# A change to a kernel

A Trainium2 kernel in raw Bass. Each change is traced through the code before it is run; then its result is given, and at the end why.

## The inputs

From the reference program:

~~~python
D_MODEL = 1024
BATCH = 1
SEQ = 512
DEPTH = 1
DEC_BATCH = 1
DEC_SEQ = 32
PAST_LEN = 128
CHUNK = 64
CONV_WIDTH = 31
D_CONV = D_MODEL
D_GMLP = D_MODEL
GMLP_CHUNK = 128
GMLP_GROUPS = 8
GMLP_GROUP_DIM = D_GMLP // GMLP_GROUPS
N_GROUPS = 4
EXPERTS_PER_GROUP = 8
N_EXPERTS = N_GROUPS * EXPERTS_PER_GROUP
TOP_K = 2
D_EXPERT = D_MODEL // 4
D_IN = 2 * D_CONV + 2 * D_GMLP + 2 * D_MODEL
EPS = 1e-6
kernel_name = "hybrid_conv_gmlp_hmoe_stream_step"
_drawn_inputs = setup_inputs
def setup_inputs(seed: int = 0) -> dict:
    key = jax.random.key(seed)
    ks = jax.random.split(key, 40)
    f32 = jnp.float32
    nrm = lambda k, shape, s: jax.random.normal(k, shape, f32) * s
    L = DEPTH
    return {
        "x_prompt": nrm(ks[0], (BATCH, SEQ, D_MODEL), 1.0),
        "x_sample": nrm(ks[1], (DEC_BATCH, DEC_SEQ, D_MODEL), 1.0),
        "cache_conv": nrm(ks[2], (L, DEC_BATCH, CONV_WIDTH - 1, D_CONV), 1.0),
        "c_prompt": nrm(ks[3], (BATCH, D_MODEL), 1.0),
        "c_sample": nrm(ks[4], (DEC_BATCH, D_MODEL), 1.0),
        "w_ada": nrm(ks[5], (L, D_MODEL, 6 * D_MODEL), 0.5 * D_MODEL ** -0.5),
        "b_ada": nrm(ks[6], (L, 6 * D_MODEL), 0.02),
        "g_norm1": 1.0 + nrm(ks[7], (L, D_MODEL), 0.02),
        "g_norm2": 1.0 + nrm(ks[8], (L, D_MODEL), 0.02),
        "w_in": nrm(ks[9], (L, D_MODEL, D_IN), D_MODEL ** -0.5),
        "b_in": nrm(ks[10], (L, D_IN), 0.02),
        "conv_w": nrm(ks[11], (L, CONV_WIDTH, D_CONV), CONV_WIDTH ** -0.5),
        "conv_b": nrm(ks[12], (L, D_CONV), 0.02),
        "ln_g": 1.0 + nrm(ks[13], (L, D_CONV), 0.02),
        "ln_b": nrm(ks[14], (L, D_CONV), 0.02),
        "w_a": nrm(ks[15], (L, D_CONV, D_MODEL), D_CONV ** -0.5),
        "v_ln_g": 1.0 + nrm(ks[16], (L, D_GMLP), 0.02),
        "v_ln_b": nrm(ks[17], (L, D_GMLP), 0.02),
        "w_s": nrm(ks[18], (L, GMLP_GROUPS, GMLP_CHUNK, GMLP_CHUNK), GMLP_CHUNK ** -0.5),
        "b_s": 1.0 + nrm(ks[19], (L, GMLP_GROUPS, GMLP_CHUNK), 0.1),
        "w_b": nrm(ks[20], (L, D_GMLP, D_MODEL), D_GMLP ** -0.5),
        "w_o": nrm(ks[21], (L, D_MODEL, D_MODEL), D_MODEL ** -0.5),
        "w_rg": nrm(ks[22], (L, D_MODEL, N_GROUPS), D_MODEL ** -0.5),
        "b_rg": nrm(ks[23], (L, N_GROUPS), 0.01),
        "w_re": nrm(ks[24], (L, D_MODEL, N_EXPERTS), D_MODEL ** -0.5),
        "b_re": nrm(ks[25], (L, N_EXPERTS), 0.01),
        "w_gate": nrm(ks[26], (L, N_EXPERTS, D_MODEL, D_EXPERT), D_MODEL ** -0.5),
        "w_up": nrm(ks[27], (L, N_EXPERTS, D_MODEL, D_EXPERT), D_MODEL ** -0.5),
        "w_down": nrm(ks[28], (L, N_EXPERTS, D_EXPERT, D_MODEL), D_EXPERT ** -0.5),
        "g_final": 1.0 + nrm(ks[29], (D_MODEL,), 0.02),
        "w_ada_f": nrm(ks[30], (D_MODEL, 2 * D_MODEL), 0.5 * D_MODEL ** -0.5),
        "b_ada_f": nrm(ks[31], (2 * D_MODEL,), 0.02),
    }
def setup_inputs(seed=0):
    import zlib
    import numpy as np
    out = dict(_drawn_inputs(seed))
    spreads = {}
    factors = {'g_norm2': 5.136,
     'b_in': 2.748,
     'conv_b': 8.0,
     'ln_g': 8.0,
     'ln_b': 8.0,
     'v_ln_g': 2.842,
     'v_ln_b': 2.873,
     'b_s': 4.05,
     'b_rg': 8.0,
     'b_re': 8.0,
     'g_final': 8.306,
     'b_ada_f': 2.812}
    for name, (base, spread) in spreads.items():
        noise = np.random.default_rng([zlib.crc32(name.encode()), seed]).standard_normal(out[name].shape)
        drawn = base * np.exp(spread * noise) if base else spread * noise
        out[name] = __import__('jax').numpy.asarray(drawn.astype(out[name].dtype))
    for name, factor in factors.items():
        out[name] = (out[name] * factor).astype(out[name].dtype)
    return out
~~~

## The kernel

This version passes the check below. Parts that the changes do not touch are left out, as marked.

~~~python
from contextlib import ExitStack
import numpy as np
import concourse.bass as bass
from concourse import mybir
F32 = mybir.dt.float32
I32 = mybir.dt.int32
U32 = mybir.dt.uint32
ALU = mybir.AluOpType
ACT = mybir.ActivationFunctionType
AX = mybir.AxisListType.X
ds = bass.ds
P = 128
D = 1024
KT = D // P
NPROMPT, NSAMPLE = 512, 32
T = NPROMPT + NSAMPLE
TT = 5
WIDTH = [P, P, P, P, NSAMPLE]
H = T // 2
# ... lines 20 to 22 left out
CONV = FULL - HIST
# ... lines 24 to 28 left out
SLOTS = 128
# ... lines 30 to 32 left out
STEPS = T // SLOTS
NLOG = NG + NE
BLK = 512
NMOD = 8 * D
O_X, O_H, O_A, O_C, O_S, O_U, O_V, O_W = 0, 5120, 9472, 14304, 18896, 23248, 27600, 32720
# ... lines 38 to 40 left out
def build(nc, a, y_out, hist_p_out, hist_s_out, v_out):
    with ExitStack() as ctx:
        def sb(name, shape, dt=F32):
            return ctx.enter_context(nc.sbuf_tensor(name, shape, dt))
        def sem(name):
            return ctx.enter_context(nc.semaphore(name))
        PS = ctx.enter_context(nc.psum_tensor("PS", [P, 8, 512], F32))
        arena = sb("arena", [P, ARENA])
        def view(at, *dims):
            n = 1
            for d in dims:
                n *= d
            v = arena[:, at:at + n]
            if len(dims) == 2:
                v = v.rearrange("p (a b) -> p a b", b=dims[1])
            if len(dims) == 3:
                v = v.rearrange("p (a b c) -> p a b c", b=dims[1], c=dims[2])
            return v
        x = view(O_X, TT, D)
        hT = view(O_H, KT, T)
        aF = view(O_A, KT, FULL)
        cv = view(O_C, KT, CONV)
        aT = view(O_S, KT, T)
        uT = view(O_U, KT, T)
        v = view(O_V, TT, D)
        mT = view(O_V, KT, T)
# ... lines 67 to 72 stand in the diff
        wsR = view(O_S + 3072, KT, P)
        VR = view(O_U + 2048, 3, P)
        W1 = [view(at, KT, BLK) for at in (O_V, O_C, O_W, O_W + 4096)]
        mod1 = view(O_S, 4 * BLK)
        WG = [view(O_A + 6144 * s, KT, DE) for s in range(2)]
        WU = [view(O_A + 6144 * s + 2048, KT, DE) for s in range(2)]
        WD = [view(O_A + 6144 * s + 4096, 2, D) for s in range(2)]
        g1b = [view(O_U, D), view(O_U + 1024, D)]
        a2b = [view(O_U + 2048, D), view(O_U + 3072, D)]
        sh2b = [view(O_H + 2048, D), view(O_H + 3072, D)]
        gn2b = view(O_A + 12288, D)
        h2 = view(O_H, 2, D)
        G = view(O_V, 2, D)
# ... lines 86 to 92 left out
        afb = [view(O_W + 2048, D), view(O_W + 3072, D)]
        shfb = [view(O_W + 4096, D), view(O_W + 5120, D)]
        gfb = view(O_W + 6144, D)
        at_w = [O_W]
        def table(*dims):
            n = 1
            for d in dims:
                n *= d
            r = view(at_w[0], *dims)
            at_w[0] += n
            return r
        ident = sb("ident", [P, P])
        meanm = sb("meanm", [P, P])
# ... lines 106 to 115 stand in the diff
        mg, sqj = tmp2[:, 0, 0:D], tmp2[:, 1, 0:D]
        rstdc = sb("rstdc", [P, CONV])
        VT = sb("VT", [P, 360])
        S1 = sb("S1", [P, 2, KT])
        c16 = sb("c16", [16, P])
        cT = sb("cT", [P, 2, KT])
        brow = sb("brow", [2, 2, BLK])
        mrow = sb("mrow", [2, 2, BLK])
        ss = sb("ss", [P, 8])
        sd = sb("sd", [P, 8])
        rs = sb("rs", [P, 8])
        vsd = sb("vsd", [P, 8])
        bn = sb("bn", [P, 2, 6])
# ... lines 129 to 133 left out
        wslot = sb("wslot", [SLOTS, TILES])
        over_expert = sb("over_expert", [1, OVER + 1], I32)
        gidx = [sb(f"gidx{b}", [SLOTS, 1], U32) for b in range(2)]
        sidx = [sb(f"sidx{b}", [SLOTS, 1], U32) for b in range(2)]
        COL_CB, COL_BIN, COL_LG, COL_LB, COL_G1, COL_MOD = 248, 256, 304, 312, 320, 328
        mod = nc.dram_tensor("mod", (2, NMOD), F32, kind="Internal").ap()
        h2d = nc.dram_tensor("h2d", (T, D), F32, kind="Internal").ap()
        pairs = nc.dram_tensor("pairs", (2 * T, D), F32, kind="Internal").ap()
        consts = sem("consts")
        c_in, x_in, vec_in, bc_in, rt_in = (sem(n) for n in ("c_in", "x_in", "vec_in", "bc_in", "rt_in"))
        ws_in, cache_in, ws_masked = sem("ws_in"), sem("cache_in"), sem("ws_masked")
        c_silu, x_sq, x_sd = sem("c_silu"), sem("x_sq"), sem("x_sd")
        start_ps, start_dr, xn_ready = sem("start_ps"), sem("start_dr"), sem("xn_ready")
# ... lines 147 to 155 stand in the diff
        ws_ps, ws_copied = sem("ws_ps"), sem("ws_copied")
        dve_step = sem("dve_step")
        act_step = sem("act_step")
        aF_written, conv_step = sem("aF_written"), sem("conv_step")
        hist_ps, hist_copied, hist_stored = sem("hist_ps"), sem("hist_copied"), sem("hist_stored")
        v_ps, v_biased, v_gelu, v_norm, v_stored = (sem(n) for n in ("v_ps", "v_biased", "v_gelu", "v_norm", "v_stored"))
        mix_ps, dve_drained, stat_ps = sem("mix_ps"), sem("dve_drained"), sem("stat_ps")
        centred, squared, c_std, c_normed, a_ready = (sem(n) for n in ("centred", "squared", "c_std", "c_normed", "a_ready"))
        merged, mix_added, gated, v_var, v_sd = (sem(n) for n in ("merged", "mix_added", "gated", "v_var", "v_sd"))
        o_ps, o_drained = sem("o_ps"), sem("o_drained")
        mb_in, mb2_in = sem("mb_in"), sem("mb2_in")
        x1_ready, x1_sd, h2_ready, h2_ps, h2_copied = (sem(n) for n in ("x1_ready", "x1_sd", "h2_ready", "h2_ps", "h2_copied"))
        h2_stored = [sem("h2_stored0"), sem("h2_stored1")]
        log_ps, log_ready, e_ready, oh_ready, rank_ps, tab_ready, tab_ps = (sem(n) for n in ("log_ps", "log_ready", "e_ready", "oh_ready", "rank_ps", "tab_ready", "tab_ps"))
        routed = sem("routed")
        gu_full = [sem("gu_full0"), sem("gu_full1")]
        wd_full = [sem("wd_full0"), sem("wd_full1")]
        g_idx, s_idx = sem("g_idx"), sem("s_idx")
        gathered = [sem("gathered0"), sem("gathered1")]
        scattered = [sem("scattered0"), sem("scattered1")]
        t_ps, hg_ready, gu_done, sil_ready, he_ready, he_ps, het_ready, down_done = (sem(n) for n in ("t_ps", "hg_ready", "gu_done", "sil_ready", "he_ready", "he_ps", "het_ready", "down_done"))
        experts_done = sem("experts_done")
        y_act, y_dve = sem("y_act"), sem("y_dve")
        fin_in, pair_in = sem("fin_in"), [sem(f"pair_in{t}") for t in range(TT)]
        f_sum, f_sd, f_out, f_stored = (sem(n) for n in ("f_sum", "f_sd", "f_out", "f_stored"))
# ... lines 181 to 205 left out
        q8 = table(2 * TT, STEPS)
# ... lines 207 to 209 left out
        tile = table(2, TT)
        off = table(2, TT)
        TOH = table(2 * TT, TILES)
        FOH = table(2 * TT, SLOTS)
        R = table(2 * TT, 3 * TILES)
        un = table(TILES)
# ... lines 216 to 222 stand in the diff
        def col(i, c):
            return slice(c, c + 1) if i is None else ds(i + c, 1)
        def tiles(eng, first, last, step):
            with eng.Fori(0, (last + 1 - first) // 2) as half:
                i = half * 2
                for m in range(2):
                    step(i, first + m, (first + m + 1) % 2)
        def some_overflow(eng):
            n = eng.value_load(over_expert[0:1, OVER:OVER + 1], min_val=0, max_val=OVER)
# ... lines 232 to 239 stand in the diff
        w_a = a["w_a"][0].rearrange("(k p) n -> p k n", p=P)
        w_b = a["w_b"][0].rearrange("(k p) n -> p k n", p=P)
        w_o = a["w_o"][0].rearrange("(k p) n -> p k n", p=P)
# ... lines 243 to 248 stand in the diff
                sp.dma_start(W1[n], w_ada[:, :, n * BLK:(n + 1) * BLK]).then_inc(ada1_in[n], 16)
                if n == 0:
                    for t in range(4):
                        sp.dma_start(x[:, t, :], a["x_prompt"][0, t * P:(t + 1) * P, :]).then_inc(x_in, 16)
                    sp.dma_start(x[0:NSAMPLE, 4, :], a["x_sample"][0]).then_inc(x_in, 16)
                    sp.dma_start(mod1[0:2, :], a["b_ada"][:, 0:4 * BLK].to_broadcast([2, 4 * BLK])).then_inc(ada1_bias_in, 16)
            def pair_loads(base, left, left0, right, right0):
                with sp.Fori(0, 8 // 2) as half:
                    i = half * 2
                    for b in range(2):
                        c_left, c_right = sp.snap(i * P + (left0 + b * P)), sp.snap(i * P + (right0 + b * P))
                        sp.wait_ge(w_used, i + (base + b - 1))
                        sp.sem_inc(loads_begun)
                        sp.dma_start(WP[b][:, 0], left[:, :, ds(c_left, P)]).then_inc(w_full[b], 16)
                        sp.dma_start(WP[b][:, 1], right[:, :, ds(c_right, P)]).then_inc(w_full[b], 16)
            pair_loads(U_A, w_in, 0, w_in, D)
            with sp.Fori(0, 4 // 2) as half:
                i = half * 2
                for b in range(2):
                    sp.wait_ge(w_used, i + (U_U + b - 1))
                    sp.sem_inc(loads_begun)
                    for m in range(2):
                        sp.dma_start(WP[b][:, m], w_in[:, :, ds(i * (2 * P) + (2 * D + (2 * b + m) * P), P)]).then_inc(w_full[b], 16)
            def halves(base, src, col0):
                for b in range(2):
                    sp.wait_ge(w_used, base + b - 1)
# ... lines 275 to 295 stand in the diff
            def mod_vec(n, rows, s):
                return mod[s:s + 1, n * D:(n + 1) * D].to_broadcast([rows, D])
            for p in range(2):
                sp.wait_ge(mod_stored[p], 16 * 6)
            sp.wait_ge(w_used, U_YB + 8)
            for s, rows in ((0, P), (1, NSAMPLE)):
                sp.dma_start(g1b[s][0:rows, :], mod_vec(2, rows, s)).then_inc(mb_in, 16)
                sp.dma_start(a2b[s][0:rows, :], mod_vec(4, rows, s)).then_inc(mb_in, 16)
            sp.wait_ge(w_used, U_YA + 8)
            sp.dma_start(gn2b, a["g_norm2"].to_broadcast([P, D])).then_inc(mb2_in, 16)
            for s, rows in ((0, P), (1, NSAMPLE)):
                sp.dma_start(sh2b[s][0:rows, :], mod_vec(3, rows, s)).then_inc(mb2_in, 16)
            sp.wait_ge(a_ready, 2 * KT)
            sp.wait_ge(hist_ps, 2)
            def load_gu(i, t, b, e=None):
                e = col(i, t - 1) if e is None else e
                if t >= 3:
                    sp.wait_ge(gu_done, cnt(i, t, 1, -2))
                    sp.sem_inc(loads_begun)
                sp.dma_start(WG[b].rearrange("p k n -> p (k n)"), w_gate[e].rearrange("o p n -> (o p) n")).then_inc(gu_full[b], 16)
                sp.dma_start(WU[b].rearrange("p k n -> p (k n)"), w_up[e].rearrange("o p n -> (o p) n")).then_inc(gu_full[b], 16)
            def load_d(i, t, b, e=None):
                e = col(i, t - 1) if e is None else e
                if t >= 3:
                    sp.wait_ge(down_done, cnt(i, t, 1, -2))
                    sp.sem_inc(loads_begun)
# ... lines 322 to 343 left out
            sp.dma_start(gfb, a["g_final"].rearrange("(o n) -> o n", o=1).to_broadcast([P, D])).then_inc(fin_in, 16)
# ... lines 345 to 363 left out
        def _(pe):
            def product(bank, tile_w, act):
                for k in range(KT):
                    for h in range(2):
                        last = pe.matmul(PS[:, bank + h, 0:H], tile_w[:, k, :], act[:, k, h * H:(h + 1) * H],
                                         start=(k == 0), stop=(k == KT - 1))
                return last
            def ada(b):
                for k in range(KT):
                    last = pe.matmul(PS[0:2, 4 * b, :], cT[:, :, k], W[b][:, k, :], start=(k == 0), stop=(k == KT - 1))
                return last
            pe.wait_ge(consts, NCONST)
            pe.wait_ge(c_silu, 1)
            pe.transpose(PS[:, 0, 0:16], c16[:, :], ident[0:16, 0:16]).then_inc(start_ps, 1)
            def ada1(n):
# ... lines 379 to 382 left out
                last.then_inc(w_used, 1)
# ... lines 384 to 414 left out
            for h in range(KT):
                last = pe.transpose(PS[:, 6 + h // 4, (h % 4) * P:(h % 4 + 1) * P], wsR[:, h, :], ident[:, :])
            last.then_inc(ws_ps, 1)
            pe.wait_ge(ada1_ready, 4)
            for n in range(2 * KT):
                last = pe.transpose(PS[:, 3, 2 * n:2 * n + 2], mod1[0:2, n * P:(n + 1) * P], ident[0:2, 0:2])
# ... lines 421 to 437 stand in the diff
                    pe.wait_ge(w_full[b], i * 16 + 32 * (U_U // 2 - 1))
                    pe.wait_ge(act_drained, i + (Q_U + b - 1))
                    for m in range(2):
                        last = product(4 * b + 2 * m, WP[b][:, m], hT)
                    last.then_inc(w_used, 1)
            def histories(first):
                for j in range(KT):
                    last = pe.transpose(PS[0:HIST, 6 + j // 4, (j % 4) * P:(j % 4 + 1) * P], aF[:, j, first:first + HIST], ident[:, :])
                last.then_inc(hist_ps, 1)
            pe.wait_ge(act_drained, Q_U + 4)
            pe.wait_ge(aF_written, 4 + 2 * KT)
            histories(NPROMPT)
            full(pe, U_V)
# ... lines 451 to 461 left out
            last.then_inc(w_used, 2)
# ... lines 463 to 465 left out
            for h in range(KT):
                b = h % 2
                if h >= 2:
                    pe.wait_ge(dve_drained, h - 1)
# ... lines 470 to 473 left out
            def over_features(bank, src):
                for j in range(KT):
                    for h in range(2):
                        last = pe.matmul(PS[:, bank + h, 0:CH], meanm[:, :], src[:, j, h * CH:(h + 1) * CH],
                                         start=(j == 0), stop=(j == KT - 1))
                last.then_inc(stat_ps, 1)
# ... lines 480 to 502 stand in the diff
                if t == 4:
                    pe.wait_ge(o_drained, 2)
                for hf in range(2):
                    for k in range(KT):
                        last = pe.matmul(PS[0:WIDTH[t], (2 * t + hf) % 8, :], mT[:, k, t * P:t * P + WIDTH[t]], W[hf][:, k, :],
                                         start=(k == 0), stop=(k == KT - 1))
                    if t < 4 or hf == 0:
                        last.then_inc(o_ps, 1)
                    else:
                        last.then_inc(w_used, 2)
# ... lines 513 to 545 left out
            def turn_rows(i, t, b):
                pe.wait_ge(gathered[b], cnt(i, t, 8, 8 * (1 - b)))
                pe.sem_inc(turns_begun)
                if t >= 2:
                    pe.wait_ge(hg_ready, cnt(i, t, 2, -2))
# ... lines 551 to 596 left out
        def _(act):
# ... lines 598 to 627 left out
            act.dma_start(brb[:, 0:NG], a["b_rg"].to_broadcast([P, NG])).then_inc(rt_in, 16)
            act.dma_start(brb[:, NG:NLOG], a["b_re"].to_broadcast([P, NE])).then_inc(rt_in, 16)
            act.wait_ge(ws_ps, 1)
            act.activation(wsT[:, :, :].rearrange("p h t -> p (h t)"), PS[:, 6:8, :].rearrange("p b c -> p (b c)"), ACT.Copy).then_inc(ws_copied, 1)
            act.wait_ge(s1_ready, 1)
            for j in range(1, KT, 2):
                for s, (c0, c1) in enumerate(((0, NPROMPT), (NPROMPT, T))):
                    act.activation(hT[:, j, c0:c1], hT[:, j, c0:c1], ACT.Identity, scale=S1[:, s, j:j + 1],
                                   bias=VT[:, COL_MOD + 2 * j + s:COL_MOD + 2 * j + s + 1]).then_inc(h_ready, 1)
            act.sem_inc(act_drained, Q_A)
            def two(ap):
                return ap.rearrange("p (h t) -> p h t", h=2)
            def tile_of(buf, j, c0, n):
                return buf[:, ds(j, 1), c0:c0 + n].rearrange("p o t -> p (o t)")
            with act.Fori(0, KT // 2) as half:
                i = half * 2
                for b in range(2):
                    act.wait_ge(w_used, i + (U_A + b + 1))
                    act.wait_ge(aF_written, i * 2 + (2 + 2 * b))
                    act.activation(two(tmp[:, b, 0:T]), PS[:, 4 * b:4 * b + 2, 0:H], ACT.Identity, bias=VT[:, ds(i + (COL_BIN + b), 1)])
                    act.activation(two(tmp[:, 2 + b, 0:T]), PS[:, 4 * b + 2:4 * b + 4, 0:H], ACT.Sigmoid,
                                   bias=VT[:, ds(i + (COL_BIN + KT + b), 1)]).then_inc(act_drained, 1)
            for n in range(4):
                b = n % 2
                act.wait_ge(w_used, U_U + n + 1)
                for m in range(2):
                    j = 2 * n + m
                    last = act.activation(two(uT[:, j, :]), PS[:, 4 * b + 2 * m:4 * b + 2 * m + 2, 0:H], ACT.Gelu_apprx_tanh,
                                          bias=VT[:, COL_BIN + 2 * KT + j:COL_BIN + 2 * KT + j + 1])
                last.then_inc(act_drained, 1)
            def store_history(n, dst):
                act.wait_ge(hist_ps, n + 1)
                act.activation(histR[0:HIST, n, :], PS[0:HIST, 6:8, :].rearrange("p b c -> p (b c)"), ACT.Copy).then_inc(hist_copied, 1)
                act.wait_ge(hist_copied, n + 1)
                act.dma_start(dst, histR[0:HIST, n, :]).then_inc(hist_stored, 16)
            def v_deviation(t):
                act.wait_ge(v_var, t + 1)
                dev_col = vsd[0:WIDTH[t], t:t + 1]
                act.activation(dev_col, dev_col, ACT.Sqrt, bias=eps[0:WIDTH[t], :]).then_inc(v_sd, 1)
            store_history(0, hist_p_out)
            for t in range(TT):
                for hf in range(2):
                    act.wait_ge(v_biased, 2 * t + hf + 1)
                    vh = v[0:WIDTH[t], t, hf * 512:(hf + 1) * 512]
                    act.activation(vh, vh, ACT.Gelu_apprx_tanh).then_inc(v_gelu, 1)
                if t:
# ... lines 674 to 688 stand in the diff
            with act.Fori(0, KT) as j:
                act.wait_ge(c_normed, j + 1)
# ... lines 691 to 704 stand in the diff
                act.activation(h2T[:, :, t * P:t * P + w],
                               PS[:, H2_BANK[t]:H2_BANK[t] + 2, :].rearrange("p b (j c) -> p (b j) c", c=P)[:, :, 0:w],
                               ACT.Copy).then_inc(h2_copied, 1)
            def deviation(t, done, summed, signal, scratch):
                w = WIDTH[t]
                act.wait_ge(summed, t + 1)
                act.activation(scratch[0:w, :], x[0:w, t, :], ACT.Square, accum_out=ss[0:w, t:t + 1]).then_inc(act_step, 1)
                act.wait_ge(act_step, done + t + 1)
                act.activation(sd[0:w, t:t + 1], ss[0:w, t:t + 1], ACT.Sqrt, bias=eps[0:w, :], scale=1.0 / D).then_inc(signal, 1)
# ... lines 714 to 722 left out
            def take_rows(i, t, b):
                act.wait_ge(t_ps, cnt(i, t))
                act.activation(hG[:, b, 0:512], PS[:, 0, :], ACT.Copy).then_inc(hg_ready, 1)
            def swish_gate(i, t):
                act.wait_ge(gu_done, cnt(i, t))
                act.activation(sil, PS[:, 2, 0:DE], ACT.Silu).then_inc(sil_ready, 1)
            def weigh(i, t, b):
                act.wait_ge(down_done, cnt(i, t))
                if t >= 3:
                    act.wait_ge(scattered[b], cnt(i, t, 8, -8 * (1 + b)))
                act.activation(Y[:, b, 0:512], PS[:, 4 + 2 * b, :], ACT.Copy, scale=wslot[:, col(i, t - 1)]).then_inc(y_act, 1)
# ... lines 734 to 754 left out
        def _(dve):
            steps_done = [0]
            def then(ins):
                steps_done[0] += 1
                ins.then_inc(dve_step, 1)
                dve.wait_ge(dve_step, steps_done[0])
            def rows_of(banks, w):
                return banks.rearrange("p b (j c) -> p (b j) c", c=P)[:, :, 0:w]
            def two(ap):
                return ap.rearrange("p (h t) -> p h t", h=2)
# ... lines 765 to 781 left out
            def add_ada1(n):
                cols = slice(n * BLK, (n + 1) * BLK)
# ... lines 784 to 821 left out
            with dve.Fori(0, KT // 2) as half:
                i = half * 2
                dve.wait_ge(aF_written, i * 2 + 8)
                for k in range(TAPS):
                    for b in range(2):
                        acc, src = tile_of(cv, i + b, 0, CONV), tile_of(aF, i + b, k, CONV)
                        tap = VT[:, ds(i + (k * KT + b), 1)]
                        if k == 0:
                            dve.tensor_scalar(acc, src, tap, VT[:, ds(i + (COL_CB + b), 1)], ALU.mult, ALU.add).then_inc(conv_step, 1)
                        else:
                            dve.wait_ge(conv_step, i * TAPS + (2 * (k - 1) + b + 1))
                            dve.scalar_tensor_tensor(out=acc, in0=src, scalar=tap, in1=acc, op0=ALU.mult, op1=ALU.add).then_inc(conv_step, 1)
            def normalise_v(t):
# ... lines 835 to 845 left out
                dve.tensor_tensor(vt, vt, vbb[0:w, :], ALU.add).then_inc(v_norm, 1)
            dve.wait_ge(bc_in, 64)
            for t in range(TT):
                w = WIDTH[t]
                for hf in range(2):
# ... lines 851 to 853 left out
                    else:
                        dve.wait_ge(w_used, U_V + 2)
                    cols = slice(hf * 512, (hf + 1) * 512)
                    dve.tensor_tensor(v[0:w, t, cols], PS[0:w, g % 6, :], bvb[0:w, cols], ALU.add).then_inc(v_biased, 1)
# ... lines 858 to 860 left out
            for h in range(KT):
                b = h % 2
                dve.wait_ge(mix_ps, h + 1)
                if h >= 2:
                    dve.wait_ge(gated, h - 1)
                dve.tensor_tensor(tmp[:, b, 0:NPROMPT].rearrange("p (c t) -> p c t", t=P),
                                  PS[:, 2 * b, :].rearrange("p (c t) -> p c t", t=P),
                                  bsb[:, h:h + 1, :].to_broadcast([P, 4, P]), ALU.add).then_inc(mix_added, 1)
                dve.tensor_tensor(tmp[:, b, NPROMPT:T], PS[:, 2 * b + 1, 0:NSAMPLE], bsb[:, h, 0:NSAMPLE], ALU.add).then_inc(dve_drained, 1)
                dve.wait_ge(mix_added, h + 1)
                dve.wait_ge(dve_drained, h + 1)
                dve.tensor_tensor(uT[:, h, :], uT[:, h, :], tmp[:, b, 0:T], ALU.mult).then_inc(gated, 1)
            dve.wait_ge(stat_ps, 1)
            for j in range(KT):
# ... lines 875 to 899 stand in the diff
                then(dve.scalar_tensor_tensor(out=a2b[s][0:rows, :], in0=a2b[s][0:rows, :], scalar=1.0, in1=gn2b[0:rows, :],
                                              op0=ALU.add, op1=ALU.mult))
            for t in range(TT):
                w, s = WIDTH[t], t // 4
                for hf in range(2):
                    if t < 4 or hf == 0:
                        dve.wait_ge(o_ps, 2 * t + hf + 1)
                    else:
                        dve.wait_ge(w_used, U_O + 2)
                    cols = slice(hf * 512, (hf + 1) * 512)
                    dve.tensor_tensor(mg[0:w, cols], PS[0:w, (2 * t + hf) % 8, :], g1b[s][0:w, cols], ALU.mult).then_inc(o_drained, 1)
                dve.wait_ge(o_drained, 2 * t + 2)
                dve.tensor_tensor(x[0:w, t, :], x[0:w, t, :], mg[0:w, :], ALU.add).then_inc(x1_ready, 1)
# ... lines 913 to 920 left out
                dve.tensor_tensor(h2[0:w, t % 2, :], h2[0:w, t % 2, :], sh2b[s][0:w, :], ALU.add).then_inc(h2_ready, 1)
# ... lines 922 to 999 left out
            for k in range(2):
                then(dve.tensor_scalar(pid[:, k, :], tokid[:, :], 1.0, float(k * T + 1), ALU.mult, ALU.add))
                half = slice(k * TT, (k + 1) * TT)
# ... lines 1003 to 1020 left out
            def take_hidden(i, t):
                dve.wait_ge(he_ps, cnt(i, t))
                dve.tensor_copy(heT.rearrange("p k s -> p (k s)"), PS[:, 3, 0:2 * SLOTS]).then_inc(het_ready, 1)
            def weigh(i, t, b):
                dve.wait_ge(down_done, cnt(i, t))
                if t >= 3:
                    dve.wait_ge(scattered[b], cnt(i, t, 8, -8 * (1 + b)))
                dve.tensor_scalar(Y[:, b, 512:1024], PS[:, 5 + 2 * b, :], wslot[:, col(i, t - 1)], None, ALU.mult).then_inc(y_dve, 1)
# ... lines 1029 to 1052 left out
            def finish(t):
# ... lines 1054 to 1056 left out
                then(dve.reciprocal(rs[0:w, t:t + 1], sd[0:w, t:t + 1]))
                then(dve.scalar_tensor_tensor(out=o, in0=x[0:w, t, :], scalar=rs[0:w, t:t + 1], in1=afb[s][0:w, :],
                                              op0=ALU.mult, op1=ALU.mult))
                dve.tensor_tensor(o, o, shfb[s][0:w, :], ALU.add).then_inc(f_out, 1)
            for t in range(TT):
                w, s = WIDTH[t], t // 4
                o = pair_rows[0][0:w, t, :]
                dve.wait_ge(pair_in[t], 32)
                then(dve.tensor_tensor(o, o, pair_rows[1][0:w, t, :], ALU.add))
                then(dve.tensor_tensor(o, o, g2b[s][0:w, :], ALU.mult))
                dve.tensor_tensor(x[0:w, t, :], x[0:w, t, :], o, ALU.add).then_inc(f_sum, 1)
                if t:
                    finish(t - 1)
# ... lines 1070 to 1079 stand in the diff
                               pattern=[[1, P]], channel_multiplier=-1).then_inc(consts, 1)
            pool.affine_select(out=valid[:, :], in_=valid[:, :], compare_op=ALU.is_gt, fill=0.0, base=T,
                               pattern=[[-P, TT]], channel_multiplier=-1).then_inc(consts, 1)
            pool.iota(iotaI[:, :], pattern=[[1, SLOTS]], base=0, channel_multiplier=0).then_inc(consts, 1)
            pool.iota(tokidI[:, :], pattern=[[P, TT]], base=0, channel_multiplier=1).then_inc(consts, 1)
            pool.memset(meanm[:, :], 1.0 / D).then_inc(consts, 1)
            pool.memset(ones[:, :], 1.0).then_inc(consts, 1)
            pool.memset(eps[:, :], EPS).then_inc(consts, 1)
            pool.memset(ss[:, :], 1.0).then_inc(consts, 1)
            for m in range(STEPS):
                pool.memset(steps[:, m:m + 1], float(SLOTS * (m + 1))).then_inc(consts, 1)
            pool.memset(aF[:, :, 0:HIST], 0.0).then_inc(aF_written, 4)
            pool.wait_ge(ws_in, 16)
# ... lines 1093 to 1104 stand in the diff
                    pool.wait_ge(act_drained, i + (Q_A + b + 1))
                    for at, n, first in ((HIST, NPROMPT, 0), (2 * HIST + NPROMPT, NSAMPLE, NPROMPT)):
                        pool.tensor_tensor(aF[:, ds(i + b, 1), at:at + n].rearrange("p o t -> p (o t)"), tmp[:, b, first:first + n],
                                           tmp[:, 2 + b, first:first + n], ALU.mult).then_inc(aF_written, 1)
            pool.wait_ge(v_norm, TT)
            pool.dma_start(v_out, v[0:NSAMPLE, 4, :]).then_inc(v_stored, 16)
            pool.wait_ge(v_stored, 16)
# ... lines 1112 to 1121 stand in the diff
            last_token, last_pair = pool.to_reg(T - 1), pool.to_reg(2 * T - 1)
            def gather(i, t, b):
                if t >= 3:
                    pool.wait_ge(t_ps, cnt(i, t, 1, -2))
                pool.tensor_copy(gidx[b][:, :], tokI[:, col(i, t - 1)]).then_inc(g_idx, 1)
                pool.wait_ge(g_idx, cnt(i, t))
                pool.sem_inc(gathers_begun)
# ... lines 1129 to 1131 left out
            def scatter(i, t, b):
                if t >= 3:
                    pool.wait_ge(scattered[b], cnt(i, t, 8, -8 * (1 + b)))
                pool.tensor_copy(sidx[b][:, :], pairI[:, col(i, t - 1)]).then_inc(s_idx, 1)
                pool.wait_ge(s_idx, cnt(i, t))
                pool.wait_ge(y_act, cnt(i, t))
                pool.wait_ge(y_dve, cnt(i, t))
                pool.sem_inc(scatters_begun)
# ... lines 1140 to 1160 left out
            pool.sem_inc(experts_done)
# ... lines 1162 to 1179 left out
~~~

## The check

Each version is built for the chip and then run in the instruction-level simulator with its race detector on. The run must end, and the outputs must be finite and agree with the reference within bounds. A version can fail by a data race, a semaphore race, a deadlock, NaN or inf, wrong values, a read of memory that it has not written, or a refusal by the build. The simulator fills memory that was never written with NaN and refuses most reads of bytes that still belong to an earlier tile. The race detector takes semaphore waits and drains, with what follows from them, as order. Queue order serves between TensorE's matmuls and transposes, except in the row-tile case below; on another engine it does not order a compute instruction's write after an earlier compute instruction's read, whatever the distance. It also counts as data races, when nothing orders them, two engines on one PSUM bank and 32-partition quadrant, reads included; two matmuls from different row tiles of one tiling mode into one bank and quadrant; and two Pool instructions in which different Q7 cores both read or both write the same 16 partitions, the cores being counted from each operand's start partition. A wait on an engine's compute instruction covers its earlier compute instructions. Most reads of SBUF or PSUM bytes last written under another tensor's name are refused, padding included.

## Change 1, to the kernel above

~~~diff
--- before.py
+++ after.py
@@ -67,6 +67,7 @@
         sq = view(O_V, KT, CONV)
         W = [view(O_W + 4096 * s, KT, BLK) for s in range(2)]
         WP = [view(O_W + 4096 * s, 4, KT, P) for s in range(2)]
+        WC = [view(O_C + 1024 * c, 2, BLK) for c in range(4)]
         xn = view(O_U, 2, D)
         cacheR = view(O_S, 3, D)[:, 2, :]
         histR = view(O_S, 2, D)
@@ -106,10 +107,12 @@
         before = sb("before", [P, P])
         ones = sb("ones", [P, P])
         eps = sb("eps", [P, 1])
+        pick = sb("pick", [P, 2, 2])
         vecs = sb("vecs", [P, KT * T])
         bsb = vecs[:, 0:1024].rearrange("p (h t) -> p h t", t=P)
         bvb, vgb, vbb = (vecs[:, 1024 * n:1024 * (n + 1)] for n in (1, 2, 3))
         h2T = vecs[:, :].rearrange("p (k t) -> p k t", t=T)
+        mod_sum = vecs[:, 0:4 * BLK].rearrange("p (b s n) -> p b s n", b=2, s=2)
         wsT = sb("wsT", [P, KT, P])
         tmp = sb("tmp", [P, 4, CONV])
         tmp2 = tmp[:, :, :].rearrange("p (a b) t -> p a (b t)", b=2)
@@ -147,9 +150,12 @@
         w_full = [sem("w_full0"), sem("w_full1")]
         w_used = sem("w_used")
         act_drained = sem("act_drained")
+        mod_in = [sem(f"mod_in{c}") for c in range(4)]
+        bias_in = [sem("bias_in0"), sem("bias_in1")]
+        mod_step, mod_ps, mod_drained = sem("mod_step"), sem("mod_ps"), sem("mod_drained")
         mod_added = sem("mod_added")
         mod_stored = [sem("mod_stored0"), sem("mod_stored1")]
-        loads_begun, turns_begun, gathers_begun, scatters_begun = (sem(n) for n in ("loads_begun", "turns_begun", "gathers_begun", "scatters_begun"))
+        loads_begun, turns_begun, gathers_begun, scatters_begun, mod_loads_begun = (sem(n) for n in ("loads_begun", "turns_begun", "gathers_begun", "scatters_begun", "mod_loads_begun"))
         ada1_in = [sem(f"ada1_in{n}") for n in range(4)]
         ada1_bias_in, ada1_ready, mod1_ps = (sem(n) for n in ("ada1_bias_in", "ada1_ready", "mod1_ps"))
         xt_ps, xt_copied, s1_ready, h_ready = (sem(n) for n in ("xt_ps", "xt_copied", "s1_ready", "h_ready"))
@@ -216,7 +222,7 @@
         ocmp = table(OVER, NE)
         oex = table(OVER)
         assert at_w[0] <= ARENA
-        NCONST = 12 + STEPS
+        NCONST = 14 + STEPS
         block = ctx.enter_context(nc.Block())
         def cnt(i, c, per=1, more=0):
             return c * per + more if i is None else i * per + (c * per + more)
@@ -232,8 +238,10 @@
             return eng.If(n > ALWAYS - NE)
         def full(eng, n):
             eng.wait_ge(w_full[n % 2], 32 * (n // 2 - 1))
-        U_A, U_U, U_V, U_ADA2, U_YB, U_YA, U_O = 4, 12, 16, 18, 30, 38, 46
-        Q_A, Q_U, Q_ADA2, Q_YB, Q_YA = 4, 12, 16, 28, 36
+        U_A, U_U, U_V, U_YB, U_YA, U_O = 4, 12, 16, 18, 26, 34
+        Q_A, Q_U, Q_YB = 4, 12, 16
+        NGATE = 2 * KT
+        NB = 12
         w_ada = a["w_ada"][0].rearrange("(k p) n -> p k n", p=P)
         w_adaf = a["w_ada_f"].rearrange("(k p) n -> p k n", p=P)
         w_in = a["w_in"][0].rearrange("(k p) n -> p k n", p=P)
@@ -243,6 +251,7 @@
         w_gate = a["w_gate"][0].rearrange("e (p k) n -> e p (k n)", p=P)
         w_up = a["w_up"][0].rearrange("e (p k) n -> e p (k n)", p=P)
         w_down = a["w_down"][0].rearrange("e (k p) n -> e p k n", p=P)
+        b_adaf = a["b_ada_f"].rearrange("(o n) -> o n", o=1)
         @block.sync
         def _(sp):
             for n in range(4):
@@ -275,21 +284,6 @@
                     for m in range(2):
                         sp.dma_start(W[b][:, 4 * m:4 * m + 4, :], src[:, 4 * m:4 * m + 4, col0 + b * BLK:col0 + (b + 1) * BLK]).then_inc(w_full[b], 16)
             halves(U_V, w_in, 3 * D)
-            b_adaf = a["b_ada_f"].rearrange("(o n) -> o n", o=1)
-            for m in range(2):
-                sp.wait_ge(w_used, U_ADA2 + m - 1)
-                sp.dma_start(W[m], w_ada[:, :, (4 + m) * BLK:(5 + m) * BLK]).then_inc(w_full[m], 16)
-                sp.dma_start(brow[:, m, :], a["b_ada"][:, (4 + m) * BLK:(5 + m) * BLK].to_broadcast([2, BLK])).then_inc(w_full[m], 16)
-            for first, count, src, bias, col0 in ((2, 6, w_ada, a["b_ada"], 6 * BLK), (8, 4, w_adaf, b_adaf, 0)):
-                with sp.Fori(0, count // 2) as half:
-                    i = half * 2
-                    for b in range(2):
-                        sp.wait_ge(w_used, i + (U_ADA2 + first + b - 1))
-                        sp.sem_inc(loads_begun)
-                        sp.wait_ge(mod_added, i + (first + b - 1))
-                        sp.sem_inc(loads_begun)
-                        sp.dma_start(W[b], src[:, :, ds(i * BLK + (col0 + b * BLK), BLK)]).then_inc(w_full[b], 16)
-                        sp.dma_start(brow[:, b, :], bias[:, ds(i * BLK + (col0 + b * BLK), BLK)].to_broadcast([2, BLK])).then_inc(w_full[b], 16)
             pair_loads(U_YB, w_in, 5 * D, w_b, 0)
             pair_loads(U_YA, w_in, 4 * D, w_a, 0)
             halves(U_O, w_o, 0)
@@ -421,17 +415,15 @@
             last.then_inc(mod1_ps, 1)
             pe.wait_ge(ws_copied, 1)
             pe.wait_ge(h_ready, 2 * KT)
-            def pair_products(base, q0, left_act, right_act):
-                with pe.Fori(0, 8 // 2) as half:
-                    i = half * 2
-                    for b in range(2):
-                        pe.wait_ge(w_full[b], i * 16 + 32 * (base // 2 - 1))
-                        pe.wait_ge(act_drained, i + (q0 + b - 1))
-                        if base >= U_YB:
-                            pe.wait_ge(dve_drained, i + (base - U_YB + 9 + b))
-                        product(4 * b, WP[b][:, 0], left_act)
-                        product(4 * b + 2, WP[b][:, 1], right_act).then_inc(w_used, 1)
-            pair_products(U_A, Q_A, hT, hT)
+            def pair(b, left_act, right_act):
+                product(4 * b, WP[b][:, 0], left_act)
+                product(4 * b + 2, WP[b][:, 1], right_act).then_inc(w_used, 1)
+            with pe.Fori(0, KT // 2) as half:
+                i = half * 2
+                for b in range(2):
+                    pe.wait_ge(w_full[b], i * 16 + 32 * (U_A // 2 - 1))
+                    pe.wait_ge(act_drained, i + (Q_A + b - 1))
+                    pair(b, hT, hT)
             with pe.Fori(0, 4 // 2) as half:
                 i = half * 2
                 for b in range(2):
@@ -480,23 +472,46 @@
             pe.wait_ge(conv_step, TAPS * KT)
             pe.wait_ge(hist_copied, 2)
             over_features(6, cv)
-            pe.wait_ge(dve_drained, KT)
-            with pe.Fori(0, 12 // 2) as half:
-                i = half * 2
-                for b in range(2):
-                    pe.wait_ge(w_full[b], i * 16 + 32 * (U_ADA2 // 2 - 1))
-                    pe.wait_ge(act_drained, i + (Q_ADA2 + b - 1))
-                    ada(b).then_inc(w_used, 1)
+            def gated_use(i, u, b, right_act):
+                pe.wait_ge(w_full[b], cnt(i, u, 16, 16 * (U_YB - b) - 32))
+                pe.wait_ge(act_drained, cnt(i, u, 1, Q_YB - 1))
+                if u >= 2:
+                    pe.wait_ge(dve_drained, cnt(i, u, 1, KT - 1))
+                pair(b, hT, right_act)
+            def sum_mod(i, u, b):
+                m = u - 2
+                pe.wait_ge(mod_step, cnt(i, m, 16, 16))
+                if m >= 2:
+                    pe.wait_ge(mod_drained, cnt(i, m, 1, -1))
+                for q in range(4):
+                    for s in range(2):
+                        last = pe.matmul(PS[0:2, 4 * b + q, 512 - P:512], pick[:, s, :], mod_sum[:, b, s, q * P:(q + 1) * P],
+                                         start=(s == 0), stop=(s == 1))
+                last.then_inc(mod_ps, 1)
+            pe.wait_ge(gated, KT)
+            gated_use(None, 0, 0, uT)
             pe.wait_ge(squared, KT)
-            pe.wait_ge(act_drained, Q_YB)
             over_features(4, sq)
-            pair_products(U_YB, Q_YB, hT, uT)
-            pe.wait_ge(a_ready, 2 * KT)
-            pair_products(U_YA, Q_YA, hT, aT)
+            pe.wait_ge(centred, KT)
+            pe.wait_ge(c_std, 1)
+            gated_use(None, 1, 1, uT)
+            for u in (2, 3):
+                gated_use(None, u, u % 2, uT)
+                sum_mod(None, u, u % 2)
+            for first, count, right_act in ((4, 4, uT), (KT, 6, aT)):
+                if first == KT:
+                    pe.wait_ge(a_ready, 2 * KT)
+                with pe.Fori(0, count // 2) as half:
+                    i = half * 2
+                    for b in range(2):
+                        gated_use(i, first + b, b, right_act)
+                        sum_mod(i, first + b, b)
+            for b in range(2):
+                gated_use(None, NGATE - 2 + b, b, aT)
             full(pe, U_O)
             full(pe, U_O + 1)
             pe.wait_ge(merged, 2 * KT)
-            pe.wait_ge(act_drained, Q_YA + 8)
+            pe.wait_ge(act_drained, Q_YB + NGATE)
             def project(t):
                 if t == 3:
                     pe.wait_ge(h2_copied, 1)
@@ -674,15 +689,19 @@
                     v_deviation(t - 1)
             v_deviation(TT - 1)
             store_history(1, hist_s_out)
-            for b in range(2):
-                act.wait_ge(w_used, U_ADA2 + b + 1)
-                act.activation(mrow[:, b, :], PS[0:2, 4 * b, :], ACT.Copy).then_inc(act_drained, 1)
-            with act.Fori(0, 10 // 2) as half:
-                i = half * 2
-                for b in range(2):
-                    act.wait_ge(w_used, i + (U_ADA2 + b + 3))
-                    act.wait_ge(mod_stored[b], i * 8 + 16)
-                    act.activation(mrow[:, b, :], PS[0:2, 4 * b, :], ACT.Copy).then_inc(act_drained, 1)
+            def gate(i, u, b):
+                gate_col = COL_BIN + (5 * KT if u < KT else 3 * KT)
+                act.wait_ge(w_used, cnt(i, u, 1, U_YB + 1))
+                act.activation(two(tmp[:, b, 0:T]), PS[:, 4 * b:4 * b + 2, 0:H], ACT.Sigmoid,
+                               bias=VT[:, col(i, gate_col + u)]).then_inc(act_drained, 1)
+            def drain_mod(i, u, b):
+                m = u - 2
+                act.wait_ge(mod_ps, cnt(i, m, 1, 1))
+                if m >= 2:
+                    act.wait_ge(mod_stored[b], cnt(i, m, 8, -8 * b))
+                act.activation(mrow[:, b, :].rearrange("p (q n) -> p q n", n=P), PS[0:2, 4 * b:4 * b + 4, 512 - P:512],
+                               ACT.Copy).then_inc(mod_drained, 1)
+            gate(None, 0, 0)
             act.wait_ge(stat_ps, 2)
             act.activation(two(rstdc[:, :]), PS[:, 4:6, 0:CH], ACT.Sqrt, bias=eps[:, :]).then_inc(c_std, 1)
             act.wait_ge(hist_stored, 32)
@@ -691,14 +710,18 @@
                 for at, n, first in ((0, NPROMPT, 0), (NPROMPT, NSAMPLE, SAMPLE0)):
                     act.activation(tile_of(aT, j, at, n), tile_of(cv, j, first, n), ACT.Silu,
                                    bias=VT[:, ds(j + COL_LB, 1)], scale=VT[:, ds(j + COL_LG, 1)]).then_inc(a_ready, 1)
-            for base, q0, gate_col in ((U_YB, Q_YB, 5 * KT), (U_YA, Q_YA, 4 * KT)):
-                with act.Fori(0, KT // 2) as half:
+            gate(None, 1, 1)
+            for u in (2, 3):
+                gate(None, u, u % 2)
+                drain_mod(None, u, u % 2)
+            for first, count in ((4, 4), (KT, 6)):
+                with act.Fori(0, count // 2) as half:
                     i = half * 2
                     for b in range(2):
-                        act.wait_ge(w_used, i + (base + b + 1))
-                        act.wait_ge(dve_drained, i + (base - U_YB + 9 + b))
-                        act.activation(two(tmp[:, b, 0:T]), PS[:, 4 * b:4 * b + 2, 0:H], ACT.Sigmoid,
-                                       bias=VT[:, ds(i + (COL_BIN + gate_col + b), 1)]).then_inc(act_drained, 1)
+                        gate(i, first + b, b)
+                        drain_mod(i, first + b, b)
+            for b in range(2):
+                gate(None, NGATE - 2 + b, b)
             def copy_h2(t):
                 w = WIDTH[t]
                 act.wait_ge(h2_ps, t + 1)
@@ -875,25 +898,48 @@
                 dve.tensor_tensor(two(cv[:, j, :]), two(cv[:, j, :]), PS[:, 6:8, 0:CH], ALU.subtract).then_inc(centred, 1)
             dve.wait_ge(centred, KT)
             dve.wait_ge(c_std, 1)
-            dve.reciprocal(rstdc[:, :], rstdc[:, :]).then_inc(dve_drained, 2)
-            dve.wait_ge(dve_drained, KT + 2)
+            then(dve.reciprocal(rstdc[:, :], rstdc[:, :]))
             dve.wait_ge(squared, KT)
             for j in range(KT):
                 dve.tensor_tensor(cv[:, j, :], cv[:, j, :], rstdc[:, :], ALU.mult).then_inc(c_normed, 1)
-            with dve.Fori(0, KT // 2) as half:
-                i = half * 2
-                for b in range(2):
-                    m_j = mT[:, ds(i + b, 1), :].rearrange("p o (h t) -> p (o h) t", h=2)
-                    dve.wait_ge(act_drained, i + (Q_YB + b + 1))
-                    dve.tensor_tensor(m_j, PS[:, 4 * b + 2:4 * b + 4, 0:H], two(tmp[:, b, 0:T]), ALU.mult).then_inc(dve_drained, 1)
-            with dve.Fori(0, KT // 2) as half:
-                i = half * 2
-                for b in range(2):
-                    m_j = mT[:, ds(i + b, 1), :].rearrange("p o (h t) -> p (o h) t", h=2)
-                    dve.wait_ge(act_drained, i + (Q_YA + b + 1))
-                    dve.tensor_tensor(two(tmp[:, 2 + b, 0:T]), PS[:, 4 * b + 2:4 * b + 4, 0:H], two(tmp[:, b, 0:T]), ALU.mult).then_inc(dve_drained, 1)
-                    dve.wait_ge(dve_drained, i + (10 + KT + b + 1))
+            def merge(i, u, b):
+                m_j = mT[:, col(i, u % KT), :].rearrange("p o (h t) -> p (o h) t", h=2)
+                dve.wait_ge(act_drained, cnt(i, u, 1, Q_YB + 1))
+                y, gate = PS[:, 4 * b + 2:4 * b + 4, 0:H], two(tmp[:, b, 0:T])
+                if u < KT:
+                    dve.tensor_tensor(m_j, y, gate, ALU.mult).then_inc(dve_drained, 1)
+                else:
+                    dve.tensor_tensor(two(tmp[:, 2 + b, 0:T]), y, gate, ALU.mult).then_inc(dve_drained, 1)
+                    dve.wait_ge(dve_drained, cnt(i, u, 1, KT + 1))
                     dve.tensor_tensor(m_j, m_j, two(tmp[:, 2 + b, 0:T]), ALU.add).then_inc(merged, 2)
+            def mod_block(i, u, b):
+                m = u - 2
+                if m >= 2:
+                    dve.wait_ge(mod_ps, cnt(i, m, 1, -1))
+                for k in range(KT):
+                    if k % 2 == 0:
+                        dve.wait_ge(mod_in[k // 2], cnt(i, m, 16, 16))
+                    for s in range(2):
+                        w, c, total = WC[k // 2][:, k % 2, :], cT[:, s, k:k + 1], mod_sum[:, b, s, :]
+                        if k == 0:
+                            dve.tensor_scalar(total, w, c, None, ALU.mult).then_inc(mod_step, 1)
+                        else:
+                            dve.wait_ge(mod_step, cnt(i, m, 16, 2 * (k - 1) + s + 1))
+                            dve.scalar_tensor_tensor(out=total, in0=w, scalar=c, in1=total, op0=ALU.mult, op1=ALU.add).then_inc(mod_step, 1)
+            dve.wait_ge(stat_ps, 2)
+            merge(None, 0, 0)
+            merge(None, 1, 1)
+            for u in (2, 3):
+                mod_block(None, u, u % 2)
+                merge(None, u, u % 2)
+            for first, count in ((4, 4), (KT, 6)):
+                with dve.Fori(0, count // 2) as half:
+                    i = half * 2
+                    for b in range(2):
+                        mod_block(i, first + b, b)
+                        merge(i, first + b, b)
+            for b in range(2):
+                merge(None, NGATE - 2 + b, b)
             dve.wait_ge(mb_in, 64)
             dve.wait_ge(mb2_in, 48)
             for s, rows in ((0, P), (1, NSAMPLE)):
@@ -1070,10 +1116,12 @@
             finish(TT - 1)
         @block.gpsimd
         def _(pool):
+            pool.memset(pick[:, :, :], 0.0).then_inc(consts, 1)
             pool.memset(ident[:, :], 0.0).then_inc(consts, 1)
             pool.memset(before[:, :], 1.0).then_inc(consts, 1)
             pool.memset(valid[:, :], 1.0).then_inc(consts, 1)
-            pool.wait_ge(consts, 3)
+            pool.wait_ge(consts, 4)
+            pool.memset(pick.rearrange("p s r -> p (s r)")[:, 0::3], 1.0).then_inc(consts, 1)
             pool.affine_select(out=ident[:, :], in_=ident[:, :], compare_op=ALU.not_equal, fill=1.0, base=0,
                                pattern=[[-1, P]], channel_multiplier=1).then_inc(consts, 1)
             pool.affine_select(out=before[:, :], in_=before[:, :], compare_op=ALU.is_gt, fill=0.0, base=0,
@@ -1093,12 +1141,6 @@
             for h in range(KT):
                 pool.affine_select(out=wsR[:, h, :], in_=wsR[:, h, :], compare_op=ALU.is_ge, fill=0.0, base=0,
                                    pattern=[[-1, P]], channel_multiplier=1).then_inc(ws_masked, 1)
-            def add_bias(b, drained, landed, added, cols):
-                pool.wait_ge(act_drained, drained)
-                pool.wait_ge(w_full[b], landed)
-                pool.tensor_tensor(mrow[:, b, :], mrow[:, b, :], brow[:, b, :], ALU.add).then_inc(mod_added, 1)
-                pool.wait_ge(mod_added, added)
-                pool.dma_start(mod[:, cols], mrow[:, b, :]).then_inc(mod_stored[b], 16)
             with pool.Fori(0, KT // 2) as half:
                 i = half * 2
                 for b in range(2):
@@ -1112,10 +1154,32 @@
             for j in range(KT):
                 pool.wait_ge(centred, j + 1)
                 pool.tensor_tensor(sq[:, j, :], cv[:, j, :], cv[:, j, :], ALU.mult).then_inc(squared, 1)
-            with pool.Fori(0, 12 // 2) as half:
-                i = half * 2
-                for b in range(2):
-                    add_bias(b, i + (Q_ADA2 + b + 1), i * 16 + 32 * (U_ADA2 // 2 - 1), i + (1 + b), ds(i * BLK + (4 + b) * BLK, BLK))
+            def load_mod(i, m, b, src, bias, c0):
+                for c in range(4):
+                    if m >= 1:
+                        pool.wait_ge(mod_step, cnt(i, m, 16, 4 * (c + 1) - 16))
+                        pool.sem_inc(mod_loads_begun)
+                    pool.dma_start(WC[c], src[:, 2 * c:2 * c + 2, c0]).then_inc(mod_in[c], 16)
+                pool.dma_start(brow[:, b, :], bias[:, c0].to_broadcast([2, BLK])).then_inc(bias_in[b], 16)
+            def add_bias(i, m, b, cols):
+                pool.wait_ge(mod_drained, cnt(i, m, 1, 1))
+                pool.sem_inc(mod_loads_begun)
+                pool.wait_ge(bias_in[b], cnt(i, m, 8, 16 - 8 * b))
+                pool.tensor_tensor(mrow[:, b, :], mrow[:, b, :], brow[:, b, :], ALU.add).then_inc(mod_added, 1)
+                pool.wait_ge(mod_added, cnt(i, m, 1, 1))
+                pool.sem_inc(mod_loads_begun)
+                pool.dma_start(mod[:, cols], mrow[:, b, :]).then_inc(mod_stored[b], 16)
+            pool.wait_ge(a_ready, 2 * KT)
+            for m in range(2):
+                load_mod(None, m, m, w_ada, a["b_ada"], slice((4 + m) * BLK, (5 + m) * BLK))
+            for first, count, src, bias, col0 in ((2, 6, w_ada, a["b_ada"], 6), (8, 4, w_adaf, b_adaf, 0)):
+                with pool.Fori(0, count // 2) as half:
+                    i = half * 2
+                    for b in range(2):
+                        add_bias(i, first - 2 + b, b, ds(i * BLK + (first + 2 + b) * BLK, BLK))
+                        load_mod(i, first + b, b, src, bias, ds(i * BLK + (col0 + b) * BLK, BLK))
+            for b in range(2):
+                add_bias(None, NB - 2 + b, b, slice((NB + 2 + b) * BLK, (NB + 3 + b) * BLK))
             pool.wait_ge(routed, 1)
             pool.wait_ge(h2_stored[0], 48)
             pool.wait_ge(h2_stored[1], 32)
~~~

### Trace

1. Hunks in the diff's order.
 - `WC`: four 1024-element views over `cv` (O_C = 14304).
 - `pick` [P,2,2] is new. `mod_sum` is `vecs[:, 0:2048]`, over `bsb` and `bvb`.
 - New semaphores `mod_in[4]`, `bias_in[2]`, `mod_step`, `mod_ps`, `mod_drained`, `mod_loads_begun`. `NCONST` grows by 2. The U_ and Q_ bases drop the 12 ada blocks.
 - Sync: the ada loads into `W` and `brow` are removed.
 - PE: `pair_products` and the second ada loop become `gated_use` and `sum_mod`, the latter writing `PS[0:2, 4b+q, 384:512]`.
 - ACT: `gate` reads banks 4b and 4b+1; `drain_mod` reads 4b to 4b+3.
 - DVE: `merge` reads banks 4b+2 and 4b+3; `mod_block` writes `mod_sum`.
 - Pool: memsets of `pick`; `load_mod` and `add_bias`.

2. `pick` and the constants. There are two more increments: the first memset and the `0::3` memset. `pool.wait_ge(consts, 4)` covers four memsets, `pick` first, so the rewrite of elements 0 and 3 is ordered. These are (s=0,r=0) and (s=1,r=1). PE waits `consts` at NCONST before its first instruction. Row s of the product is therefore the partition sum of `mod_sum[:, b, s, :]`, which is the intended vector-matrix product. This closes.

3. Does `WC` overwrite live `cv`? `WC` covers 14304 to 18400, inside `cv`'s 14304 to 18896. The last reads of `cv` are ACT's Silu, counted by `a_ready`. Pool issues the first load after `pool.wait_ge(a_ready, 2 * KT)`. The Silu waits `c_normed`, which follows `squared` and the PE mean. On the other side, the WG/WU/WD views reach into the same bytes, but Sync has already waited `mod_stored[p]` at 96, which follows the final `mod_step`. Closed on both sides.

4. Does `mod_sum` overwrite `bsb` or `bvb` while DVE still reads them? DVE's mix loop waits `dve_drained` at h+1 for h = 7, and that covers its earlier reads. The first write by `mod_block` comes later. The later `h2T` use of `vecs` follows PE work that has passed the last `sum_mod`. Closed.

5. Counts in `gated_use`. At u=0 `w_full[0]` needs 16·18−32 = 256; at u=1 `w_full[1]` needs 16+16·17−32 = 256, equal to the old 32·(18/2−1). At u=2 it needs 288. `act_drained` needs 15+u, so u=2 needs 17, which is gate 0. `dve_drained` needs 7+u, so u=2 needs 9: the eight mix drains plus merge 0. At u=15 it needs 22, which is merge 13. The banks of use u−2 are thus free of its gate and merge before `pair` writes.

6. Uses 0 and 1 against the statistics. `gated_use(0)` writes banks 0 to 3 after `gated` at KT. `over_features(4, sq)` uses banks 4 and 5. Use 1 writes banks 4 to 7 after `centred` at KT (DVE's reads of 6:8) and `c_std` (ACT's read of 4:6). `merge(0)` writes `mT` over `sq` after `stat_ps` 2. Closed.

7. Block counters. For m=0, `mod_block` raises `mod_step` to 16; the intermediate wait is 2(k−1)+s+1, so k=7, s=1 waits 14. Pool reloads chunk 0 for m=1 at `mod_step` 4 and chunk 3 at 16, both correct. `mod_in[c]` is waited at 16(m+1). `bias_in` at m=3, b=1 waits 24+8 = 32, the second load. `drain_mod` at m=2 waits `mod_stored[0]` 16 and at m=3 waits `mod_stored[1]` 16. At m=11 `add_bias` writes block 15 of 16. All close.

8. Is there a cycle? PE at use 2 waits `mod_step` 16, which needs Pool's loads (after `a_ready`, from ACT before `gate(1)`) and DVE's merges 0 and 1, whose gates follow uses 0 and 1. `add_bias(0)` waits `mod_drained` 1, which ACT gives after `sum_mod(2)`; meanwhile loads 0 and 1 have already been issued. `mod_block` at m=2 waits `mod_ps` 1. No cycle appears in the first trips, and later trips shift by one.

9. Are the banks of `sum_mod(u)` free when it writes? Take u=2, b=0, m=0. PE issues `pair(0, …)` into columns 0:272 of banks 0 to 3, raising `w_used` to 21, then `pe.wait_ge(mod_step, 16)`, then matmuls into `PS[0:2, 0..3, 384:512]`. The columns are disjoint from the pair's, and the pair's groups are complete, so `start` clearing bits loses no sum. The bank and quadrant 0 are however the same as those holding the products of use 2.

10. ACT in the same trip: `gate(None, 2, 0)` waits `w_used` 21, then reads `PS[:, 0:2, 0:H]` on all partitions. Does any wait put this before PE's `sum_mod(2)`? PE's last `act_drained` wait was 17, which is gate 0. `mod_step` 16 comes from DVE's `mod_block(2)`, which waits only `mod_in`, its own `mod_step`, and the preceding `merge(1)` with `act_drained` 18, which is gate 1. Gate 2 raises it to 19. Pool's loads for m=0 and 1 rest on `a_ready` and `mod_step`. Nothing names gate 2 before the write, and nothing makes gate 2 wait for `mod_ps`. So the PE write and ACT read of banks 0 and 1, quadrant 0, are unordered.

11. DVE in the same trip: `mod_block(2)` comes before `merge(2)`. The 16th `mod_step` releases PE while `merge(2)` is still ahead, reading `PS[:, 2:4, 0:H]` after `act_drained` 19. PE writes banks 2 and 3 with `q` = 2 and 3. `merge` has no wait on `mod_ps`, and `sum_mod` none on `dve_drained` beyond 9, while merge 2 is the increment to 11. This is a second unordered pair.

12. The drain: `drain_mod(2)` waits `mod_ps` 1 and reads `PS[0:2, 0:4, 384:512]`, including banks 2 and 3, while `merge(2)` reads the same banks on DVE after gate 2. No wait joins them; the Trainium skill's page on PSUM states that a ScalarE read against a VectorE read on one bank and quadrant collides even at disjoint columns. The middle trips (u=6, b=0) repeat all three pairs: `mod_drained` at m=4 waits 3, which follows gate 5 only.

13. Does disjointness of columns or of quadrants save it? `sum_mod` writes partitions 0 and 1, in quadrant 0, and `gate` and `merge` read all 128 partitions. The PSUM page gives the bank as 2 KiB per partition, 512 fp32, so columns 0:272 and 384:512 share it. The check counts exactly this case.

14. New operands: the tensor_scalar and scalar_tensor_tensor forms take [P,1] scalars from `cT` in SBUF, the matmul writes PSUM from SBUF operands, and Pool touches only SBUF. No build refusal is visible in the printed lines.

15. Weighing. Arithmetic, counters and aliasing all close, and no deadlock shows. The bank sharing between `sum_mod(u)` and the still unread products of use u is unordered from the very first modulation block, on ACT and on DVE alike. It depends on missing waits rather than a lucky schedule. The forecast is a data race reported as a PSUM bank conflict, first met around use 2.

Verdict before the run: it fails with a data race (chance of passing: 5 in 100).

### Result

The version failed with a data race.

~~~text
PsumBankConflict: PSUM bank conflict (core 0): PE WRITE(PS) and the earlier Activation READ(PS) both use PSUM bank 0, partitions 0-31, and nothing orders them: the earlier instruction is Activation instruction #98 and engine PE is only synchronized with Activation instructions through #97.
Prior Instruction I-2350 : ACT Activation wait:S[w_used]>=21 out=[dt.float32@tmp_set:[[2296, 128], [1, 544]]] in=[dt.float32@PS_set:[[4096, 128], [512, 2], [1, 272]], dt.float32@VT_set+298:[[360, 128], [1, 1]], 1, 0] func=ActivationFunctionType.Sigmoid  update:S[act_drained]++1
Current Instruction I-1177 :  PE Matmult wait:S[mod_step]>=16 out=[dt.float32@PS_set+384:[[4096, 2], [1, 128]]] in=[dt.float32@vecs_set:[[4352, 128], [1, 128]], dt.float32@pick_set:[[4, 128], [1, 2]]] start_tensor_calc=True stop_tensor_calc=False tile_size=(128, 32) tile_position=(0, 0) 
~~~

## Why change 1 failed

Another version passed the same check. Against the failing version (the hunks that bear on the fault; 4 others are left out):

~~~diff
--- before.py
+++ after.py
@@ -417,13 +417,13 @@
             pe.wait_ge(h_ready, 2 * KT)
             def pair(b, left_act, right_act):
                 product(4 * b, WP[b][:, 0], left_act)
-                product(4 * b + 2, WP[b][:, 1], right_act).then_inc(w_used, 1)
+                return product(4 * b + 2, WP[b][:, 1], right_act)
             with pe.Fori(0, KT // 2) as half:
                 i = half * 2
                 for b in range(2):
                     pe.wait_ge(w_full[b], i * 16 + 32 * (U_A // 2 - 1))
                     pe.wait_ge(act_drained, i + (Q_A + b - 1))
-                    pair(b, hT, hT)
+                    pair(b, hT, hT).then_inc(w_used, 1)
             with pe.Fori(0, 4 // 2) as half:
                 i = half * 2
                 for b in range(2):
@@ -477,24 +477,24 @@
                 pe.wait_ge(act_drained, cnt(i, u, 1, Q_YB - 1))
                 if u >= 2:
                     pe.wait_ge(dve_drained, cnt(i, u, 1, KT - 1))
-                pair(b, hT, right_act)
+                if u >= 4:
+                    pe.wait_ge(mod_added, NB if u >= NGATE - 2 else cnt(i, u, 1, -3))
+                return pair(b, hT, right_act)
             def sum_mod(i, u, b):
                 m = u - 2
                 pe.wait_ge(mod_step, cnt(i, m, 16, 16))
-                if m >= 2:
-                    pe.wait_ge(mod_drained, cnt(i, m, 1, -1))
                 for q in range(4):
                     for s in range(2):
                         last = pe.matmul(PS[0:2, 4 * b + q, 512 - P:512], pick[:, s, :], mod_sum[:, b, s, q * P:(q + 1) * P],
                                          start=(s == 0), stop=(s == 1))
-                last.then_inc(mod_ps, 1)
+                last.then_inc(w_used, 1)
             pe.wait_ge(gated, KT)
-            gated_use(None, 0, 0, uT)
+            gated_use(None, 0, 0, uT).then_inc(w_used, 1)
             pe.wait_ge(squared, KT)
             over_features(4, sq)
             pe.wait_ge(centred, KT)
             pe.wait_ge(c_std, 1)
-            gated_use(None, 1, 1, uT)
+            gated_use(None, 1, 1, uT).then_inc(w_used, 1)
             for u in (2, 3):
                 gated_use(None, u, u % 2, uT)
                 sum_mod(None, u, u % 2)
@@ -507,7 +507,7 @@
                         gated_use(i, first + b, b, right_act)
                         sum_mod(i, first + b, b)
             for b in range(2):
-                gated_use(None, NGATE - 2 + b, b, aT)
+                gated_use(None, NGATE - 2 + b, b, aT).then_inc(w_used, 1)
             full(pe, U_O)
             full(pe, U_O + 1)
             pe.wait_ge(merged, 2 * KT)
@@ -694,13 +694,6 @@
                 act.wait_ge(w_used, cnt(i, u, 1, U_YB + 1))
                 act.activation(two(tmp[:, b, 0:T]), PS[:, 4 * b:4 * b + 2, 0:H], ACT.Sigmoid,
                                bias=VT[:, col(i, gate_col + u)]).then_inc(act_drained, 1)
-            def drain_mod(i, u, b):
-                m = u - 2
-                act.wait_ge(mod_ps, cnt(i, m, 1, 1))
-                if m >= 2:
-                    act.wait_ge(mod_stored[b], cnt(i, m, 8, -8 * b))
-                act.activation(mrow[:, b, :].rearrange("p (q n) -> p q n", n=P), PS[0:2, 4 * b:4 * b + 4, 512 - P:512],
-                               ACT.Copy).then_inc(mod_drained, 1)
             gate(None, 0, 0)
             act.wait_ge(stat_ps, 2)
             act.activation(two(rstdc[:, :]), PS[:, 4:6, 0:CH], ACT.Sqrt, bias=eps[:, :]).then_inc(c_std, 1)
@@ -711,17 +704,11 @@
                     act.activation(tile_of(aT, j, at, n), tile_of(cv, j, first, n), ACT.Silu,
                                    bias=VT[:, ds(j + COL_LB, 1)], scale=VT[:, ds(j + COL_LG, 1)]).then_inc(a_ready, 1)
             gate(None, 1, 1)
-            for u in (2, 3):
-                gate(None, u, u % 2)
-                drain_mod(None, u, u % 2)
-            for first, count in ((4, 4), (KT, 6)):
+            for first, count in ((2, 6), (KT, 8)):
                 with act.Fori(0, count // 2) as half:
                     i = half * 2
                     for b in range(2):
                         gate(i, first + b, b)
-                        drain_mod(i, first + b, b)
-            for b in range(2):
-                gate(None, NGATE - 2 + b, b)
             def copy_h2(t):
                 w = WIDTH[t]
                 act.wait_ge(h2_ps, t + 1)
@@ -926,18 +911,27 @@
                         else:
                             dve.wait_ge(mod_step, cnt(i, m, 16, 2 * (k - 1) + s + 1))
                             dve.scalar_tensor_tensor(out=total, in0=w, scalar=c, in1=total, op0=ALU.mult, op1=ALU.add).then_inc(mod_step, 1)
+            def add_bias(i, u, b):
+                m = u - 2
+                dve.wait_ge(bias_in[b], cnt(i, m, 8, 16 - 8 * b))
+                if m >= 2:
+                    dve.wait_ge(mod_stored[b], cnt(i, m, 8, -8 * b))
+                dve.tensor_tensor(mrow[:, b, :].rearrange("p (q n) -> p q n", n=P), PS[0:2, 4 * b:4 * b + 4, 512 - P:512],
+                                  brow[:, b, :].rearrange("p (q n) -> p q n", n=P), ALU.add).then_inc(mod_added, 1)
             dve.wait_ge(stat_ps, 2)
             merge(None, 0, 0)
             merge(None, 1, 1)
             for u in (2, 3):
                 mod_block(None, u, u % 2)
                 merge(None, u, u % 2)
+                add_bias(None, u, u % 2)
             for first, count in ((4, 4), (KT, 6)):
                 with dve.Fori(0, count // 2) as half:
                     i = half * 2
                     for b in range(2):
                         mod_block(i, first + b, b)
                         merge(i, first + b, b)
+                        add_bias(i, first + b, b)
             for b in range(2):
                 merge(None, NGATE - 2 + b, b)
             dve.wait_ge(mb_in, 64)
~~~

`gated_use` for use 2 finishes its products in banks 0 to 3 and raises `w_used` to 21. That releases the ACT Sigmoid, whose printed wait is `w_used>=21` and which reads banks 0 and 1. PE's `sum_mod` waits only `mod_step` 16, then writes columns 384:512 of banks 0 to 3, partitions 0 and 1. PE's last `act_drained` wait was 17. `mod_step` 16 follows `mod_block(2)` on DVE, which runs after `merge(1)` with `act_drained` 18, while gate 2 makes it 19. So PE is ordered after ACT #97 but not #98, as the message says.

The deciding rule, from the check and the PSUM page: two engines on one bank and quadrant conflict, even at disjoint columns.

The repair cures this. `pair` no longer raises `w_used`; the last matmul of `sum_mod` does, so the gate, and `merge` behind it, starts only after the row sums. The drain moves from ACT's `drain_mod` to DVE's `add_bias`, after `merge`, and PE's wait on `mod_added` guards the next use of those banks.

A chip would be harmed if the accesses overlap: the PSUM page measures `PSUM_COLLISION` and wrong read data for a TensorE write against a ScalarE read on one bank and quadrant. A chip was not run.

The trace in hindsight. Steps 9 and 10 decided it, and the reported pair is the one step 10 names. Step 12 is false in one clause: "mod_drained at m=4 waits 3, which follows gate 5 only". Count 3 is the drain of m=2, use 4, so it follows gate 4; the order after gate 5 comes through `merge(5)` (`act_drained` 22) and `mod_step`. The u=6 pairs remain unordered all the same.

The PE and DVE pair of step 11 and the ACT and DVE pair of step 12 were not reported. The code supports both, and the passing version has neither: `merge` follows `sum_mod` through the gate, and `add_bias` follows `merge` on DVE. Steps 9 to 12 rest on printed lines; step 4's claim about `h2T` does not, since the lines that raise `h2_ps` are left out.

To carry over. When a change adds matmuls into spare columns of a PSUM bank still holding undrained products, check that a semaphore orders them against every reader of that bank and quadrant; disjoint columns do not, and a wait on the new operand does so only if its producer was itself ordered after those readers.
